# A change to a kernel

A Trainium2 kernel in raw Bass. Each change is traced through the code before it is run; then its result is given, and at the end why.

## The inputs

From the reference program:

~~~python
D_MODEL = 1024
BATCH = 1
SEQ = 512
DEPTH = 1
D_MIX = D_MODEL
DN_WIDTH = D_MIX // 2
DN_HEAD_K = 128
DN_HEAD_V = 128
DN_HEADS = DN_WIDTH // DN_HEAD_V
CONV_WIDTH = 4
CHUNK = 64
DF_WIDTH = D_MIX - DN_WIDTH
DF_HEAD_QK = 64
DF_HEAD_V = 2 * DF_HEAD_QK
DF_HEADS = DF_WIDTH // DF_HEAD_V
Q_BLOCK = 128
EPS = 1e-6
DN_QK = DN_HEADS * DN_HEAD_K
DN_V = DN_HEADS * DN_HEAD_V
DF_QK = DF_HEADS * 2 * DF_HEAD_QK
DF_V = DF_HEADS * DF_HEAD_V
COL_SIZES = (DN_QK, DN_QK, DN_V, DN_V, DN_HEADS, DN_HEADS, DF_QK, DF_QK, DF_V, DF_V)
IN_COLS = sum(COL_SIZES)
COL_OFFSETS = tuple(int(o) for o in np.cumsum(COL_SIZES)[:-1])
N_META = 16
D_FF = 2816
RET_HEADS = 4
RET_DK = 256
RET_DV = 512
RET_CHUNK = 128
ATT_HEADS = 8
ATT_DH = 128
IDX_HEADS = 8
IDX_DH = 64
TOPK_MAX = 256
DSA_QBLOCK = 32
ROPE_THETA = 10000.0
RET_QK = RET_HEADS * RET_DK
RET_V = RET_HEADS * RET_DV
ATT_W = ATT_HEADS * ATT_DH
IDX_Q = IDX_HEADS * IDX_DH
D_IN = sum(IN_SPLITS)
_drawn_inputs = setup_inputs
def setup_inputs(seed=0):
    out = dict(first_inputs(seed))
    for name, value in second_inputs(seed + 1).items():
        if name != "x":
            out[name + "_2"] = value
    return out
def setup_inputs(seed=0):
    import zlib
    import numpy as np
    out = dict(_drawn_inputs(seed))
    spreads = {}
    factors = {'q_gain': 2.765,
     'k_gain': 3.041,
     'lambda_q1': 8.0,
     'lambda_k1': 8.0,
     'lambda_k2': 21.64,
     'df_out_gain': 2.93,
     'ffn1_norm_2': 5.893,
     'mix_norm_2': 4.23,
     'ffn2_norm_2': 7.811,
     'final_norm_2': 8.269,
     'lambda_q2': 3.98}
    for name, (base, spread) in spreads.items():
        noise = np.random.default_rng([zlib.crc32(name.encode()), seed]).standard_normal(out[name].shape)
        drawn = base * np.exp(spread * noise) if base else spread * noise
        out[name] = __import__('jax').numpy.asarray(drawn.astype(out[name].dtype))
    for name, factor in factors.items():
        out[name] = (out[name] * factor).astype(out[name].dtype)
    return out
~~~

## The kernel

This version passes the check below. Parts that the changes do not touch are left out, as marked.

~~~python
from contextlib import ExitStack
import numpy as np
import concourse.bass as bass
from concourse import mybir
F32 = mybir.dt.float32
F32R = mybir.dt.float32r
ALU = mybir.AluOpType
ACT = mybir.ActivationFunctionType
AX = mybir.AxisListType
P = 128
D = 1024
KD = D // P
T = 512
M = 16
TT = M + T
HALF = TT // 2
TQ = slice(M, TT)
NQ = T // P
# ... lines 19 to 39 left out
RING = 4
LO_PIECES = 4
SQUARES_BEFORE_LAST = 1 + 3 * 2 * KD + RET_H * 8
OUT_PARTS = [(0, 2), (2, 4), (4, KD - 1), (KD - 1, KD)]
def results():
    r = []
    add = lambda key, blocks=0: r.append((key, blocks))
    for j in range(12):
        add(("qkv", j), 1)
        if j == 1:
            add(("norm", 0))
# ... lines 51 to 59 stand in the diff
        nonlocal point
        for key in aside_results(point):
            add(key, 4 if key == ("dv", 1) else 1 if key in ASIDE_DENSE else 0)
# ... lines 63 to 94 left out
    assert point == POINTS * NQ
    while point < LAST_POINT:
        aside()
    for i in LATE_HEADS:
        add(("ho", i))
# ... lines 100 to 103 left out
    add(("norm", 2))
# ... lines 105 to 108 left out
    for s in range(IX_STEPS):
        add(("is", 1 + s // 4, s % 4))
# ... lines 111 to 154 left out
    add(("norm", 5))
    return r
def ffn_results(add, i):
    for f in range(KF):
        add(("gate", i, f), 1)
        if f == 0:
            add(("norm", 2 * i - 1))
        add(("up", i, f), 1)
    for d in range(KD):
        if (i, d) == (2, KD - 1):
            add(("down", i, "first half"))
            add(("norm", 4))
# ... lines 167 to 169 left out
POINTS = 18
ASIDE_DENSE = [("dqk", 0), ("dqk", 4)] + [("dz", j) for j in range(4)] + [("dv", 1)] + \
    [("dqk", j + c) for j in range(1, 4) for c in (0, 4)] + [("z", j) for j in range(4)]
DF_START = 2 * POINTS
# ... lines 174 to 176 left out
LAST_POINT = DF_START + 2 * (DF_STEPS - 1) + 8
def aside_units():
    return [(key, u) for key in ASIDE_DENSE for u in range(32 if key[0] == "dv" else 8)]
def dense_points():
    units, points = aside_units(), []
    for count, first, last in STRETCHES:
        share = [SHARE[p % POINTS] for p in range(first, last + 1)]
        for t in range(count):
            p = first + next(i for i in range(len(share)) if sum(share[:i + 1]) * count > t * sum(share))
# ... lines 186 to 194 left out
def aside_blocks(p):
    ends = [at for at, (key, u) in zip(DENSE_POINTS, ASIDE_UNITS) if u % 8 == 7]
    return sum(at < p for at in ends)
# ... lines 198 to 204 stand in the diff
def norm_point(i):
    p = dense_done(("dqk", i)) + 1
    return p + 1 if (p + 1) % POINTS == POINTS - 1 else p
def norm_at(p, stage):
    return [i for i in range(8) if norm_point(i) + stage == p]
def df_at(p, late):
    s, odd = divmod(p - DF_START, 2)
    s -= late
    return s if 0 <= s < DF_STEPS else None
def aside_results(p):
    keys = [k for key in ASIDE_DENSE if dense_done(key) == p for k in ([("dv", 0), key] if key[0] == "dv" else [key])]
    keys += [("hn", 8 + i) for i in norm_at(p, 1)]
    keys += [("ho", i) for i, first in HO_POINT.items() if first + 1 == p]
    if p >= DF_START and (p - DF_START) % 2 == 0:
        for name, late in (("S", 0), ("PT", 2), ("PV", 3)):
            s = df_at(p, late)
            if s is not None:
# ... lines 222 to 227 stand in the diff
TOP_EARLY = range(4, IX_STEPS)
GATES_KEPT = 5
GATE_RS = 1
# ... lines 231 to 235 left out
def att_head(s):
    pair, j, _ = att_step(s)
# ... lines 238 to 242 left out
def projection_units(g):
    units = []
    for key, _ in projection_keys(g):
# ... lines 246 to 259 left out
def fill_places():
    units, complete = {}, {}
    for g in range(ATT_H // 2):
        todo = projection_units(g + 1)
        cost, places, before = sum(u[3] for u in todo), 2 * PAIR_STEPS, 0
        for u in todo:
# ... lines 266 to 268 left out
            if u[0][0] != "ao" and (u is todo[-1] or todo[todo.index(u) + 1][0] != u[0]):
# ... lines 270 to 275 left out
ROTATED = [k for k, _ in RESULTS if k[0] in ("ik", "iq", "aq", "ak")]
TURNED = {k: i + 1 for i, k in enumerate(ROTATED)}
PLACE = {}
FREE = {}
_bank, _count, _main, _delta, _first = {}, {}, 1, 0, 0
for _key, _ in RESULTS:
# ... lines 282 to 285 left out
    elif _key in ASIDE_DENSE:
        _p = {("dv", 1): (2, 2), ("dqk", 4): (0, 1), ("dz", 1): (0, 1), ("dz", 3): (0, 1), ("dqk", 5): (2, 1)}.get(_key, (4, 1))
    elif _key in [("ho", i) for i in LATE_HEADS]:
# ... lines 289 to 291 left out
    elif _key[0] in ("qkv", "ab", "ab_t"):
# ... lines 293 to 299 left out
    elif _key in (("rq", 0, 0), ("rq", 0, 1)):
        _p = (_key[2], 1)
    elif _key[0] in ("aq", "ak", "av", "AS", "AP", "AV"):
# ... lines 303 to 316 left out
    elif _key[0] in ("PT", "PV"):
# ... lines 318 to 334 left out
    elif _key[0] in ("dv", "rv"):
        READY[_key] = ("used", _b + 4)
    elif _key[0] in ("hn", "ho"):
# ... lines 338 to 342 left out
BLOCKS = _b
BLOCKS_PADDED = -(-BLOCKS // RING) * RING
# ... lines 345 to 399 left out
        self.engine, self.sem, self.count, self.last = engine, sem, 0, None
    def own(self, ins):
        self.count += 1
        ins.then_inc(self.sem, 1)
        self.last = (self.sem, self.count)
    def sig(self, ins, sem, value):
        ins.then_inc(sem, 1)
        self.last = (sem, value)
    def sync(self):
        self.engine.wait_ge(*self.last)
def build(nc, w_dram, x_dram, meta_dram, const_dram, small_dram, rot_dram, dec_dram, out_dram):
    with ExitStack() as ctx:
        def sb(name, shape, dt=F32, scope=ctx):
            return scope.enter_context(nc.sbuf_tensor(name, shape, dt))
        def sem(name):
            return ctx.enter_context(nc.semaphore(name))
        w_raw = [sb(f"w_raw{i}", [P, 1024]) for i in range(RING)]
        w_hi = [sb(f"w_hi{i}", [P, 1024], F32R) for i in range(RING)]
        w_lo = [sb(f"w_lo{i}", [P, 1024], F32R) for i in range(RING)]
# ... lines 419 to 422 left out
        square = [sb(f"square{i}", [P, TT]) for i in range(2)]
        rs = [sb(f"rs{i}", [P, TT]) for i in range(2)]
        xt = [sb(f"xt{i}", [P, TT]) for i in range(2)]
# ... lines 426 to 439 left out
        with ExitStack() as scope:
# ... lines 441 to 443 left out
            dqk = fb("dqk", [P, 8, T])
# ... lines 445 to 451 left out
            Sx = [[fb(f"score{i}{c}", [P, T]) for c in range(2)] for i in range(2)]
            Pm = [Sx[i][0] for i in range(2)]
# ... lines 454 to 456 left out
            sums_ = [fb(f"sum{i}", [P, 2]) for i in range(2)]
            ab = fb("ab", [P, NQ, 8])
# ... lines 459 to 467 left out
            lamt = fb("lamt", [P, 8])
# ... lines 469 to 472 left out
        with ExitStack() as mix:
# ... lines 474 to 482 left out
            ga = ya[:GATES_KEPT] + [buffer[:, 0:T] for buffer in (*xt, rs[GATE_RS])]
# ... lines 484 to 520 left out
        s_small = sem("small_loaded")
        s_const = sem("const_loaded")
        s_gain = sem("gains_loaded")
# ... lines 524 to 529 stand in the diff
        s_evac = {p: sem(f"evac_bank{p[0]}_{p[1]}") for p in sorted({(a, b) for a, b, _ in PLACE.values()})}
        s_eps = sem("eps_set")
        s_sq = sem("square_made")
# ... lines 533 to 549 left out
        s_dfp = sem("diff_prob")
        s_dfa = sem("diff_scalar")
# ... lines 552 to 584 left out
        rs0, squares0 = dsz[:, 0, :], [dqk[:, k, :] for k in range(KD)]
# ... lines 586 to 606 left out
        def slot(key):
            bank, n, _ = PLACE[key]
            return psum[bank // 2][:, bank % 2 * 512:(bank % 2 + n) * 512]
# ... lines 610 to 616 left out
        block = ctx.enter_context(nc.Block())
        @block.sync
        def _(sp):
# ... lines 620 to 626 stand in the diff
            with sp.Fori(1, BLOCKS_PADDED // RING) as i:
                for j in range(RING):
                    sp.wait_ge(s_lo, i * (RING * LO_PIECES) + LO_PIECES * (j + 1 - RING))
                    sp.dma_start(w_raw[j][:], w_dram[i, j]).then_inc(s_raw[j], 16)
            for i, (k0, k1) in enumerate(OUT_PARTS):
                sp.wait_ge(s_y, i + 1)
                sp.dma_start(out_dram[:, k0:k1, 0:256], h[:, k0:k1, M:M + 256]).then_inc(s_out, 16)
        @block.scalar
        def _(act):
            A = Own(act, s_a)
            made = {"w": 0, "sq": 0, "rs": 0, "x": 0, "table": None}
            def w_split(upto):
                while made["w"] < min(upto + 1, BLOCKS_PADDED):
                    b = made["w"]
                    act.wait_ge(s_raw[b % RING], 16 * (b // RING + 1))
                    if b >= RING:
                        act.wait_ge(s_used, b - RING + 1)
                    nc.scalar.activation(w_hi[b % RING][:], w_raw[b % RING][:], ACT.Copy).then_inc(s_hi, 1)
                    made["w"] += 1
            def ahead(key, blocks=1):
                w_split(BLOCK[key] + blocks - 1 + RING - 1)
            def squares(srcs):
                for src in srcs:
                    q = made["sq"]
                    if q >= KD + 2:
                        act.wait_ge(s_sqd, q - KD - 1)
                    w = src.shape[-1]
                    nc.scalar.activation(square[q % 2][:, 0:w], src, ACT.Square).then_inc(s_sq, 1)
                    made["sq"] += 1
            def squares_chunk(n):
                q = made["sq"]
                act.wait_ge(s_sqd, q - KD - 1)
                nc.scalar.activation(heads(square[q % 2][:, 0:T]), qkv[:, 0:4, n * P:n * P + P], ACT.Square).then_inc(s_sq, 1)
                made["sq"] += 1
            def rsqrt(key, scale, w):
                r = made["rs"]
                if made["table"] != LN_EXP:
                    nc.scalar.preload_act_table_set(LN_EXP)
                    made["table"] = LN_EXP
                if r >= 2:
                    act.wait_ge(s_rsd, r - 1)
                wait_result(act, key)
                if w == T:
                    src, dst = slot(key)[:, 0:T], rs0 if key == ("norm", 0) else rs[r % 2][:, 0:T]
                else:
                    src = slot(key)[:].rearrange("p (a c) -> p a c", a=2)[:, :, 0:HALF]
                    dst = rs[r % 2][:].rearrange("p (a c) -> p a c", a=2)
                A.sig(nc.scalar.activation(dst, src, ACT.Ln, bias=eps[:, 0:1], scale=scale), *evac_at(key))
                A.sync()
                A.sig(nc.scalar.activation(dst, dst, ACT.Exp, scale=-0.5), s_rs, r + 1)
                made["rs"] += 1
            def x_high(n, k0=0, c0=0, dst=x_hi):
                for k in range(k0, k0 + n):
                    m = made["x"]
                    act.wait_ge(s_xt, m + 1)
                    o = dst[:, k, c0:TT] if dst is x_hi else dst[:, k, :]
                    A.sig(nc.scalar.activation(o, xt[m % 2][:, c0:TT], ACT.Copy), s_xhi, m + 1)
                    made["x"] += 1
# ... lines 685 to 688 left out
            def ffn(i, c0):
# ... lines 690 to 694 left out
                def w_next(b, g, per):
                    b += RING - 1
                    act.wait_ge(s_raw[b % RING], g * (16 * per // RING) + 16 * (b // RING + 1))
                    act.wait_ge(s_used, g * per + (b - RING + 1))
                    nc.scalar.activation(w_hi[b % RING][:], w_raw[b % RING][:], ACT.Copy).then_inc(s_hi, 1)
                made["table"] = None
                def pair(g, first):
                    for j in range(2):
                        gk = ("gate", i, first + j)
                        w_next(b0 + 2 * (first + j), g, 4)
                        s_, v = evac_in(gk, g)
                        act.wait_ge(s_, v)
                        nc.scalar.activation(square[j][:, 0:width], square[j][:, 0:width], ACT.Silu).then_inc(s_fsilu, 1)
                        w_next(b0 + 2 * (first + j) + 1, g, 4)
                        act.wait_ge(s_xt, g * 2 + (m0 + first + j + 1))
                        nc.scalar.activation(f_hi[:, g * 2 + (first + j), c0:TT], xt[j][:, c0:TT], ACT.Copy).then_inc(s_xhi, 1)
                pair(0, 0)
                with act.Fori(0, KF // 2 - 1) as g:
# ... lines 713 to 717 left out
                if i == 1:
                    for j in range(KD + 1):
                        if j < KD:
                            w_split(b1 + 3 * j + RING - 1)
                        if j:
                            wait_evac(act, ("down", i, j - 1))
                            nc.scalar.activation(x_hi[:, j - 1, :], h[:, j - 1, :], ACT.Copy, scale=sml("mix_gain", j - 1)).then_inc(s_uhi, 1)
                        if j < KD:
                            w_split(b1 + 3 * j + 2 + RING - 1)
                else:
                    for j in range(KD - 1):
                        w_split(b1 + 3 * j + 3 + RING - 1)
                        act.wait_ge(s_acc, SQUARES_BEFORE_LAST + 2 * j + 1)
                        nc.scalar.activation(h[:, j, TQ], h[:, j, TQ], ACT.Copy, scale=sml("final_gain", j)).then_inc(s_gained, 1)
                    w_split(BLOCKS_PADDED - 1)
# ... lines 733 to 736 left out
            for i in range(4):
                act.dma_start(h[:, 2 * i:2 * i + 2, TQ], x_dram[:, 2 * i:2 * i + 2]).then_inc(s_x[i], 16)
# ... lines 739 to 742 left out
            made["table"] = LN_EXP
            act.wait_ge(s_gain, 16)
            for k in range(KD):
# ... lines 746 to 754 stand in the diff
            rsqrt(("norm", 0), 1.0 / D, T)
            made["table"] = None
            srcs = [qkv[:, j, :] for j in range(8)]
            for j in range(8):
# ... lines 759 to 762 left out
                if j >= 3:
                    x_high(1, j - 3, M)
            ahead(("qkv", 8))
            x_high(1, 5, M)
            A.sync()
# ... lines 768 to 778 stand in the diff
            A.own(nc.scalar.activation(beta[:], ab[:, :, 0:4], ACT.Exp, scale=-1.0))
            A.sync()
            A.own(nc.scalar.activation(tA[:], tA[:], ACT.Ln, bias=1.0))
# ... lines 782 to 785 left out
            w_split(BLOCK[ASIDE_DENSE[0]] + RING - 1)
            act.wait_ge(s_df, 1)
            wait_result(act, ("lam",))
            A.sig(nc.scalar.activation(lamt[:, 2:4], slot(("lam",))[:, 0:2], ACT.Exp), *evac_at(("lam",)))
# ... lines 790 to 792 left out
                A.sig(ins, s_da, da[0])
            point = [FIRST_POINT]
# ... lines 795 to 801 stand in the diff
                        if name == "dv":
                            for i in range(2):
                                wait_result(act, ("dv", i))
                                A.sig(nc.scalar.activation(dv[:, 2 * i:2 * i + 2, :].rearrange("p a c -> p (a c)"),
                                                           slot(("dv", i))[:, :], ACT.Copy), *evac_at(("dv", i)))
                            continue
                        wait_result(act, key)
                        src, dst = slot(key)[:, 0:T], (dsz if name == "dz" else dqk)[:, j % 8, :]
                        if name == "z":
# ... lines 811 to 831 stand in the diff
                    A.own(nc.scalar.activation(dsz[:, j, :], dsz[:, j, :], ACT.Silu))
# ... lines 833 to 838 stand in the diff
                if s is not None:
                    n, i = s % NQ, s % 2
                    w = (n + 1) * P
                    act.wait_ge(s_df, 2 + s)
# ... lines 843 to 848 stand in the diff
                    key = ("PT", e // NQ, e % NQ)
                    if e:
                        wait_result(act, ("PV", (e - 1) // NQ, (e - 1) % NQ))
                    wait_result(act, key)
                    A.sig(nc.scalar.activation(PTs[:, 0:w], slot(key)[:, 0:w], ACT.Copy), *evac_at(key))
# ... lines 854 to 857 left out
            for n in range(NQ):
# ... lines 859 to 862 left out
                for _ in range(3):
                    aside()
                for l in range(5):
                    wait_result(act, ("Z", n, l))
                    A.sig(nc.scalar.activation(Z[:].rearrange("p h c -> p (h c)"), slot(("Z", n, l))[:, 0:T], ACT.Copy), *evac_at(("Z", n, l)))
# ... lines 868 to 870 left out
                A.sig(nc.scalar.activation(u[:].rearrange("p h c -> p (h c)"), slot(("u", n))[:, 0:T], ACT.Copy), *evac_at(("u", n)))
                for _ in range(4):
                    aside()
                wait_result(act, ("o", n))
                A.sig(nc.scalar.activation(qkv[:, 0:4, n * P:n * P + P], heads(slot(("o", n))[:, 0:T]), ACT.Copy), *evac_at(("o", n)))
# ... lines 876 to 881 left out
            squares([dqk[:, 3, :]])
            rsqrt(("ho", 3), 1.0 / P, T)
            for i in (4, 5, 6):
                x_high(1, i, M, mixed_hi)
            rsqrt(("ho", 7), 1.0 / P, T)
            made["table"] = None
            for j in range(4):
# ... lines 889 to 891 left out
                if j:
                    x_high(1, j - 1, M, mixed_hi)
            for i in (3, 7):
                x_high(1, i, M, mixed_hi)
            for j in range(KD):
                ahead(("wo", j))
                if j:
                    x_high(1, j - 1)
# ... lines 900 to 922 left out
            for j in range(4):
# ... lines 924 to 926 left out
                if j == 0:
                    act.wait_ge(s_turned, TURNED[("ik",)])
                    nc.scalar.activation(ik[0:64, :], ik[64:128, :], ACT.Copy).then_inc(s_ik, 1)
            def pack(at):
                for c, part in ((0, x2_hi), (16, x2_hi), (32, x2_lo)):
                    nc.scalar.activation(xm[:, :, c:c + 16], part[:, :, at:at + 16], ACT.Copy).then_inc(s_xm, 1)
# ... lines 933 to 1064 left out
            for j in range(KD):
                ahead(("mx", j))
                if j:
                    x_high(1, j - 1, M)
            x_high(1, KD - 1, M)
            ffn(2, M)
            for a in range(2):
                key = ("norm", 4 + a)
# ... lines 1073 to 1085 left out
        def _(dve):
            V = Own(dve, s_v)
            made = {"rs": 0, "x": 0, "acc": 0}
            def split(makers, c0=0, k0=0, hi=x_hi, lo=x_lo, ks=None):
                d0 = c0 if hi is x_hi else 0
                ks = ks or range(k0, k0 + len(makers))
                def low(m, k):
                    dve.wait_ge(s_xhi, m + 1)
                    V.sig(nc.vector.tensor_tensor(lo[:, k, d0:], xt[m % 2][:, c0:TT],
                                                  hi[:, k, d0:].bitcast(F32), ALU.subtract), s_xlo, m + 1)
                for i, maker in enumerate(makers):
# ... lines 1097 to 1099 left out
                    maker(xt[m % 2][:, c0:TT], m)
                    made["x"] += 1
                    if i:
                        low(m - 1, ks[i - 1])
                low(made["x"] - 1, ks[-1])
# ... lines 1105 to 1113 left out
            def few(name, key, scale, dst):
                wait_result(dve, key)
                V.sync()
                V.sig(nc.vector.tensor_tensor(dst[0:8, 0:T], slot(key)[0:8, 0:T], scale[0:8], ALU.mult), s_few, {"ab": 1, "iw": 2}[name])
                if name == "ab":
# ... lines 1119 to 1124 stand in the diff
                    dve.wait_ge(s_x[k // 2], 16)
# ... lines 1126 to 1135 stand in the diff
            def normed(k):
                m = made["x"]
                if m >= 2:
                    V.sync()
                V.sig(nc.vector.scalar_tensor_tensor(xt[m % 2][:, M:TT], h[:, k, TQ], sml("norm_gain", k), rs0, ALU.mult, ALU.mult),
                      s_xt, m + 1)
                made["x"] += 1
            def normed_low(k):
                dve.wait_ge(s_xhi, k + 1)
                V.sig(nc.vector.tensor_tensor(x_lo[:, k, M:TT], xt[k % 2][:, M:TT], x_hi[:, k, M:TT].bitcast(F32), ALU.subtract),
                      s_xlo, k + 1)
            def head_norm(i):
# ... lines 1148 to 1152 left out
                else:
                    t = dqk[:, i - 8, :]
# ... lines 1155 to 1160 left out
            V.own(nc.vector.tensor_tensor(lamt[0:64, 0:1], sml("lq1")[0:64], sml("lk1")[0:64], ALU.mult))
            V.sig(nc.vector.tensor_tensor(lamt[0:64, 1:2], sml("lq2")[0:64], sml("lk2")[0:64], ALU.mult), s_df, 1)
# ... lines 1163 to 1209 left out
            V.own(nc.vector.reciprocal(beta[:], beta[:]))
# ... lines 1211 to 1225 left out
            def head_scaled(i, dst):
                r = made["rs"]
                dve.wait_ge(s_rs, r + 1)
                V.sig(nc.vector.scalar_tensor_tensor(dst, dqk[:, i - 4, :], sml("df_gain"), rs[r % 2][:, 0:T], ALU.mult, ALU.mult),
# ... lines 1230 to 1237 left out
            def aside():
                p = point[0]
                point[0] += 1
                for i in norm_at(p, 3):
                    head_norm(8 + i)
                for i, first in HO_POINT.items():
                    if p == first + 3 and i < 4:
                        chunk_scaled(i)
                    elif p == first + 3:
# ... lines 1247 to 1265 stand in the diff
                    w = (n + 1) * P
                    key = ("S", j, n)
                    if s >= 2:
                        wait_result(dve, ("PT", (s - 2) // NQ, (s - 2) % NQ))
                    wait_result(dve, key)
                    for c in range(2):
                        ins = nc.vector.tensor_tensor_reduce(Sx[i][c][:, 0:w], slot(key)[:, c * 512:c * 512 + w],
                                                             K("causal")[:, T - w:T], 1.0, NEG, ALU.add, ALU.max, mx[i][:, c:c + 1])
# ... lines 1274 to 1279 stand in the diff
                    key = ("PV", j, n)
                    wait_result(dve, key)
                    V.sig(nc.vector.tensor_copy(dqk[:, j, n * P:n * P + P], slot(key)[:, 0:P]), *evac_at(key))
# ... lines 1283 to 1290 left out
            for n in range(NQ):
                tok = slice(n * P, n * P + P)
                if n == 1:
                    V.sync()
                    wait_evac(dve, ("lam",))
                    V.own(nc.vector.scalar_tensor_tensor(lamt[:, 4:5], lamt[:, 2:3], LAMBDA_INIT, lamt[:, 3:4], ALU.add, ALU.subtract))
                    V.sync()
                    V.own(nc.vector.tensor_scalar(lamt[:, 5:6], lamt[:, 4:5], -1.0, None, ALU.mult))
                wait_result(dve, ("gcb", n))
                V.sync()
                V.own(nc.vector.tensor_tensor(DTt[:], heads(slot(("gcb", n))[:, 0:T]), per_token(sm[:, 0, n, :]), ALU.subtract))
# ... lines 1302 to 1422 left out
            def ffn(i, c0):
# ... lines 1424 to 1426 left out
                norm = rs[r % 2][:, 0:TT - c0]
                b0, m0 = BLOCK[("gate", i, 0)], made["x"]
                wide, f0 = c0 == 0, (i - 1) * KF
                def pair(g, first):
                    for j in range(2):
# ... lines 1432 to 1446 left out
                        nc.vector.tensor_tensor(f_lo[:, g * 2 + f, c0:TT], xt[j][:, c0:TT],
                                                f_hi[:, g * 2 + f, c0:TT].bitcast(F32), ALU.subtract).then_inc(s_xlo, 1)
# ... lines 1449 to 1479 left out
                for j in range(KD - 1 if i == 2 else KD):
                    down(("down", i, j), j, 0, w)
                    if i == 1:
                        dve.wait_ge(s_uhi, KD + j + 1)
                        nc.vector.scalar_tensor_tensor(x_lo[:, j, :], h[:, j, :], sml("mix_gain", j), x_hi[:, j, :].bitcast(F32),
                                                       ALU.mult, ALU.subtract).then_inc(s_ulo, 1)
# ... lines 1486 to 1490 left out
                def out_part(a, i):
                    k0, k1 = OUT_PARTS[i]
                    part = h[:, k0:k1, M + a * 256:M + a * 256 + 256]
                    norm = rs[0][:, a * 256:a * 256 + 256]
# ... lines 1495 to 1734 left out
            def merge(j):
                def maker(dst, m):
                    wait_evac(dve, ("gr", j))
                    V.sync()
                    V.sig(nc.vector.tensor_tensor(yr[:, j, :], yr[:, j, :], square[j % 2][:, 0:T], ALU.mult), s_gate, j + 1)
# ... lines 1740 to 1747 left out
        def _(pe):
# ... lines 1749 to 1753 left out
            def mm(out, lhsT, rhs, start, stop):
                return nc.tensor.matmul(out, lhsT, rhs, start=start, stop=stop)
            def mm3(out, a, b, start, stop):
                mm(out, a[0], b[0], start, False)
                mm(out, a[1], b[0], False, False)
                return mm(out, a[0], b[1], False, stop)
            def sums(key, n, w, ones="ones"):
# ... lines 1761 to 1767 stand in the diff
                        for a in range(2):
                            m = mm(ps[:, a * 512:a * 512 + HALF], K(ones), square[q % 2][:, a * HALF:a * HALF + HALF], i == 0, i == n - 1)
                    m.then_inc(s_sqd, 1)
                    done["sq"] += 1
                assert READY[key] == ("summed", done["sq"])
            def total(key, n, w):
# ... lines 1774 to 1776 left out
                if w == T:
                    m = mm(ps[:, 0:T], K("ones"), square[1][:, 0:T], True, True)
                else:
                    for a in range(2):
                        m = mm(ps[:, a * 512:a * 512 + HALF], K("ones"), square[1][:, a * HALF:a * HALF + HALF], True, True)
                m.then_inc(s_res, 1)
            def dense(key, parts, x=(x_hi, x_lo), made_before=None, order=range(KD), made=s_xlo):
                ps = begin(key)
                b = BLOCK[key]
                if b:
                    pe.wait_ge(s_lo, LO_PIECES * (b + 1))
                w = (w_hi[b % RING], w_lo[b % RING])
                for i, k in enumerate(order):
                    if made_before is not None:
                        pe.wait_ge(made, made_before + i + 1)
                    if b == 0:
                        pe.wait_ge(s_lo, k * LO_PIECES // KD + 1)
                    for o0, c0, c1 in parts:
                        m = mm3(ps[:, o0:o0 + c1 - c0], (w[0][:, k * P:k * P + P], w[1][:, k * P:k * P + P]),
                                (x[0][:, k, c0:c1], x[1][:, k, c0:c1]), i == 0, i == KD - 1)
# ... lines 1797 to 1802 stand in the diff
                if j == 1:
                    pe.wait_ge(s_const, 16)
                    pe.wait_ge(s_acc, 1)
                    mm(begin(("norm", 0))[:, 0:T], K("ones"), squares0[0], True, True).then_inc(s_res, 1)
# ... lines 1807 to 1809 left out
            def few_t(name, count, src):
                pe.wait_ge(s_few, count)
                ps = begin((name + "_t",))
                for n in range(NQ):
# ... lines 1814 to 1822 stand in the diff
            ps = begin(("lam",))
            mm(ps[:, 0:2], K("ones")[0:64], lamt[0:64, 0:2], True, True).then_inc(s_res, 1)
# ... lines 1825 to 1830 left out
            def aside():
                p = point[0]
                point[0] += 1
                for key, u in [unit for at, unit in zip(DENSE_POINTS, ASIDE_UNITS) if at == p]:
# ... lines 1835 to 1839 left out
                    if u % 8 == 0:
                        pe.wait_ge(s_lo, LO_PIECES * (b + 1))
                    w = (w_hi[b % RING], w_lo[b % RING])
                    if key[0] == "dv":
                        k, n = divmod(u, 4)
                        tk, ww = slice(M + n * P, M + n * P + P), slice(k % 2 * 512, k % 2 * 512 + 512)
                        m = mm3(slot(("dv", n // 2))[:, n % 2 * 512:n % 2 * 512 + 512], (x_hi[:, k, tk], x_lo[:, k, tk]),
                                (w[0][:, ww], w[1][:, ww]), k == 0, k == KD - 1)
                    else:
                        k = u
                        m = mm3(slot(key)[:, 0:T], (w[0][:, k * P:k * P + P], w[1][:, k * P:k * P + P]),
                                (x_hi[:, k, TQ], x_lo[:, k, TQ]), k == 0, k == KD - 1)
                    if u % 8 == 7:
                        m.then_inc(s_used, 1)
                for i in norm_at(p, 1):
                    sums(("hn", 8 + i), 1, T, "ones64")
                for i, first in HO_POINT.items():
                    if p == first + 1:
                        sums(("ho", i), 1, T)
                if p < DF_START or (p - DF_START) % 2:
                    return
                s = df_at(p, 0)
                if s is not None:
                    j, n = s // NQ, s % NQ
                    ps = begin(("S", j, n))
                    for c in range(2):
                        r = slice(64 * c, 64 * c + 64)
                        m = mm(ps[:, c * 512:c * 512 + (n + 1) * P], dqk[r, j, n * P:n * P + P], dqk[r, 4 + j, 0:(n + 1) * P], True, True)
                    m.then_inc(s_res, 1)
                e = df_at(p, 2)
                if e is not None:
                    j, n, i = e // NQ, e % NQ, e % 2
                    pe.wait_ge(s_dfp, e + 1)
# ... lines 1873 to 1948 left out
            def out_part(j, first, last):
                key, b = ("wo", j), BLOCK[("wo", j)]
                if first == 0:
                    begin(key)
                    pe.wait_ge(s_lo, LO_PIECES * (b + 1))
# ... lines 1954 to 1969 left out
            def ffn(i, parts):
# ... lines 1971 to 1974 left out
                def pair(g, first):
                    for j in range(4):
# ... lines 1977 to 1982 left out
                        pe.wait_ge(s_lo, g * (4 * LO_PIECES) + LO_PIECES * (b + 1))
# ... lines 1984 to 1997 left out
                def down(j, g, key, parts, used=True, beside=None):
# ... lines 1999 to 2003 left out
                    for q in range(3):
# ... lines 2005 to 2007 left out
                        pe.wait_ge(s_lo, g * (12 * LO_PIECES) + LO_PIECES * (b + 1))
# ... lines 2009 to 2036 left out
                down(KD - 1, 0, ("down", i, "first half"), [(0, M, middle)], False).then_inc(s_res, 1)
                down(KD - 1, 0, ("down", i, KD - 1), [(0, middle, TT)], True, beside)
                half_sum(1, True)
            def few_rows(out, k, w):
                low = lambda: mm(out[0:M], xm[:, k, 0:M], w[1], False, False)
# ... lines 2042 to 2045 left out
            def wide(keys):
                sl = [begin(k) for k in keys]
                b = BLOCK[keys[-1]]
                for i in range(4):
                    pe.wait_ge(s_lo, LO_PIECES * (b + i + 1))
# ... lines 2051 to 2070 left out
            def att_out(j, first, last):
                key, b = ("ao", j), BLOCK[("ao", j)]
                if first == 0:
                    begin(key)
                    pe.wait_ge(s_lo, LO_PIECES * (b + 1))
# ... lines 2076 to 2082 left out
            def unit(key, n, k, _):
# ... lines 2084 to 2086 left out
                if key[0] != "av":
# ... lines 2088 to 2090 left out
                    if k == 0:
                        begin(key)
                        pe.wait_ge(s_lo, LO_PIECES * (b + 1))
# ... lines 2094 to 2102 left out
                if n == 0:
                    pe.wait_ge(s_lo, LO_PIECES * (b + 1))
# ... lines 2105 to 2171 left out
            for hd in range(RET_H):
# ... lines 2173 to 2179 left out
                for kt in range(NQ + 1):
                    ps = begin(("rs", hd, kt))
                    keys = slice(kt * P, min(kt * P + P, TT))
# ... lines 2183 to 2192 left out
                for d in range(4):
                    ps = begin(("ry", hd, d))
                    for kt in range(NQ):
                        v = slice(d * P, d * P + P)
                        mm3(ps[:, T - RET_WIDTHS[kt]:T], (rv[:, kt, v], rv_lo[:, kt, v]), (ret_scores(rst_hi, kt), ret_scores(rst_lo, kt)),
                            kt == 0, False)
                    m = mm(ps[:, T - M:T], rvm[0:M, d * P:d * P + P], rstm[0:M, 0:M], False, True)
# ... lines 2200 to 2204 left out
                for j in range(KD):
# ... lines 2206 to 2208 left out
                    pe.wait_ge(s_lo, LO_PIECES * (b + 1))
                    w = (w_hi[b % RING], w_lo[b % RING])
# ... lines 2211 to 2218 left out
            for j in range(KD):
                dense(("mx", j), [(0, 0, T)], x=(merged_hi, merged_lo), made_before=xlo[0] if j == 0 else None)
            xlo[0] += KD
# ... lines 2222 to 2234 stand in the diff
    blocks = []
    def cols(w):
        k = w.shape[0]
# ... lines 2238 to 2249 left out
    for name, j in ASIDE_DENSE:
        if name == "dv":
            wide(w_in[:, o[8]:o[9]])
        else:
            at = {"dqk": o[6], "dz": o[9], "z": o[3]}[name] + j * P
# ... lines 2255 to 2349 left out
~~~

## The check

Each version is built for the chip and then run in the instruction-level simulator with its race detector on. The run must end, and the outputs must be finite and agree with the reference within bounds. A version can fail by a data race, a semaphore race, a deadlock, NaN or inf, wrong values, a read of memory that it has not written, or a refusal by the build. The simulator fills memory that was never written with NaN and refuses most reads of bytes that still belong to an earlier tile.

## Change 1, to the kernel above

~~~diff
--- before.py
+++ after.py
@@ -51,9 +51,9 @@
         for i in norms_after(j):
             add(("hn", i))
     add(("ab",), 1)
-    add(("ab_t",))
     for i in norms_after(12):
         add(("hn", i))
+    add(("ab_t",))
     add(("lam",))
     point = FIRST_POINT
     def aside():
@@ -198,7 +198,7 @@
 for _j in range(4):
     assert dense_done(("dqk", 4 + _j)) + 5 < DF_START + 8 * _j
 assert dense_done(("dv", 1)) + 1 < DF_START
-HO_POINT = {**{n: POINTS * (n + 1) + 2 for n in range(NQ - 1)}, **{4 + j: DF_START + 8 * j + 14 for j in range(3)}}
+HO_POINT = {**{n: POINTS * (n + 1) + 2 for n in range(NQ - 1)}, **{4 + j: DF_START + 8 * j + 15 for j in range(3)}}
 LATE_HEADS = [3, 7]
 SILU_POINT = {23 + 2 * j: j for j in range(4)}
 HEADS_OUT = [4, 5, 6, 0, 1, 2, 3, 7]
@@ -222,6 +222,8 @@
                 keys.append((name, s // NQ, s % NQ))
     return keys
 IX_STEPS = (NQ - 1) * 4
+SQUARES_VECTOR = 4
+WARMING = 4
 ATT_STEPS = ATT_H * NQ
 PAIR_STEPS = 2 * NQ
 TOP_ROUNDS = K_TOP // 8
@@ -524,6 +526,9 @@
         s_x = [sem(f"x_loaded{i}") for i in range(4)]
         s_raw = [sem(f"w_raw_loaded{i}") for i in range(RING)]
         s_hi = sem("w_hi_made")
+        s_half = sem("first_half_block_loaded")
+        s_halfhi = sem("first_half_block_hi_made")
+        s_warm = sem("warming_tile_set")
         s_lo = sem("w_lo_made")
         s_used = sem("w_block_used")
         s_res = sem("result_ready")
@@ -620,7 +625,10 @@
             for j in range(RING):
                 if j:
                     sp.wait_ge(s_x[min(j + 1, 3)], 16)
-                sp.dma_start(w_raw[j][:], w_dram[0, j]).then_inc(s_raw[j], 16)
+                    sp.dma_start(w_raw[j][:], w_dram[0, j]).then_inc(s_raw[j], 16)
+                else:
+                    sp.dma_start(w_raw[0][:, 0:512], w_dram[0, 0, :, 0:512]).then_inc(s_half, 16)
+                    sp.dma_start(w_raw[0][:, 512:1024], w_dram[0, 0, :, 512:1024]).then_inc(s_raw[0], 16)
             sp.dma_start(const[:, CAUSAL:N_KEPT], const_dram[:, CAUSAL:N_KEPT]).then_inc(s_small, 16)
             sp.dma_start(const1[:], const_dram[:, N_KEPT:N_CONST]).then_inc(s_small, 16)
             sp.dma_start(h[:, :, 0:M], meta_dram).then_inc(s_small, 16)
@@ -746,9 +754,16 @@
                 if k % 2 == 0:
                     act.wait_ge(s_x[k // 2], 16)
                 nc.scalar.activation(mixed_hi[:, k, :], h[:, k, TQ], ACT.Copy, scale=sml("norm_gain", k)).then_inc(s_uhi, 1)
-                if k % 2:
-                    w_split(k // 2 - 1 if k > 1 else 0)
-            for k in range(KD):
+                if k == 0:
+                    act.wait_ge(s_half, 16)
+                    nc.scalar.activation(w_hi[0][:, 0:512], w_raw[0][:, 0:512], ACT.Copy).then_inc(s_halfhi, 1)
+                elif k == 1:
+                    act.wait_ge(s_raw[0], 16)
+                    nc.scalar.activation(w_hi[0][:, 512:1024], w_raw[0][:, 512:1024], ACT.Copy).then_inc(s_hi, 1)
+                    made["w"] = 1
+                elif k == KD - 1:
+                    w_split(2)
+            for k in range(SQUARES_VECTOR, KD):
                 nc.scalar.activation(squares0[k], h[:, k, TQ], ACT.Square).then_inc(s_sq, 1)
             made["sq"] = KD
             act.wait_ge(s_eps, 1)
@@ -768,11 +783,11 @@
             squares(srcs[0:2])
             for j in range(9, 13):
                 ahead(("qkv", j) if j < 12 else ("ab",))
-                if j < 11:
-                    x_high(1, j - 3, M)
                 for i in norms_after(j):
                     rsqrt(("hn", i), 1.0, T)
                     squares(srcs[i + 2:i + 3])
+                if j < 11:
+                    x_high(1, j - 3, M)
             w_split(BLOCK[ASIDE_DENSE[0]] + RING - 2)
             act.wait_ge(s_g, 1)
             A.own(nc.scalar.activation(tA[:], tA[:], ACT.Exp, scale=-1.0))
@@ -795,7 +810,8 @@
             def aside():
                 p = point[0]
                 point[0] += 1
-                chains(p)
+                prob_copy(p)
+                rsqrts(p)
                 for key in ASIDE_DENSE:
                     if dense_done(key) == p:
                         name, j = key
@@ -811,21 +827,25 @@
                             src, dst = src.rearrange("p (a t) -> p a t", a=2), sz[:, :, j, :]
                         A.sig(nc.scalar.activation(dst, src, ACT.Copy), *evac_at(key))
                 w_split(BLOCK[ASIDE_DENSE[0]] + aside_blocks(p + 1) + RING - 1)
-            def chains(p):
-                for i in norm_at(p, 0):
-                    A.sync()
-                    squares([dqk[:, i, :]])
+                all_squares(p)
+                exps(p)
+            def rsqrts(p):
                 for i in norm_at(p, 2):
                     rsqrt(("hn", 8 + i), 1.0 / 64, T)
                 for i, first in HO_POINT.items():
-                    if p == first and i < 4:
+                    if p == first + 2:
+                        rsqrt(("ho", i), 1.0 / P, T)
+            def all_squares(p):
+                for i in norm_at(p, -1):
+                    A.sync()
+                    squares([dqk[:, i, :]])
+                for i, first in HO_POINT.items():
+                    if p == first - 1 and i < 4:
                         A.sync()
                         squares_chunk(i)
-                    elif p == first:
+                    elif p == first - 1:
                         wait_evac(act, ("PV", i - 4, NQ - 1))
                         squares([dqk[:, i - 4, :]])
-                    elif p == first + 2:
-                        rsqrt(("ho", i), 1.0 / P, T)
                 if p in SILU_POINT:
                     made["table"] = None
                     j = SILU_POINT[p]
@@ -833,6 +853,7 @@
                     if j == 3:
                         A.sync()
                         act.sem_inc(s_silu, 1)
+            def exps(p):
                 if p < DF_START or (p - DF_START) % 2 == 0:
                     return
                 s = df_at(p, 0)
@@ -843,6 +864,9 @@
                     for c in range(2):
                         A.sig(nc.scalar.activation(Sx[i][c][:, 0:w], Sx[i][c][:, 0:w], ACT.Exp, bias=mx[i][:, c:c + 1],
                                                    accum_out=sums_[i][:, c:c + 1]), s_dfa, 2 * s + c + 1)
+            def prob_copy(p):
+                if p < DF_START or (p - DF_START) % 2 == 0:
+                    return
                 e = df_at(p, 2)
                 if e is not None:
                     w = (e % NQ + 1) * P
@@ -1119,6 +1143,7 @@
                     V.sync()
                     dve.sem_inc(evac_at(key)[0], 1)
             V.sig(nc.vector.memset(eps[:], EPS), s_eps, 1)
+            V.sig(nc.vector.memset(square[0][:, 0:T], 0.0), s_warm, 1)
             dve.wait_ge(s_gain, 16)
             for k in range(KD):
                 if k % 2 == 0:
@@ -1126,10 +1151,12 @@
                 dve.wait_ge(s_uhi, k + 1)
                 nc.vector.scalar_tensor_tensor(mixed_lo[:, k, :], h[:, k, TQ], sml("norm_gain", k), mixed_hi[:, k, :].bitcast(F32),
                                                ALU.mult, ALU.subtract).then_inc(s_ulo, 1)
+                if 0 <= k - 3 < SQUARES_VECTOR:
+                    V.own(nc.vector.tensor_tensor(squares0[k - 3], h[:, k - 3, TQ], h[:, k - 3, TQ], ALU.mult))
             for k in range(1, KD):
-                dve.wait_ge(s_sq, k + 1)
-                if k > 1:
-                    V.sync()
+                if k >= SQUARES_VECTOR:
+                    dve.wait_ge(s_sq, k + 1 - SQUARES_VECTOR)
+                V.sync()
                 ins = nc.vector.tensor_tensor(squares0[0], squares0[0], squares0[k], ALU.add)
                 V.own(ins) if k < KD - 1 else V.sig(ins, s_acc, 1)
             made["acc"] = 1
@@ -1247,19 +1274,6 @@
                         head_scaled(i, dqk[:, i - 4, :])
                 if p < DF_START or (p - DF_START) % 2 == 0:
                     return
-                e = df_at(p, 1)
-                if e is not None:
-                    j, n, i = e // NQ, e % NQ, e % 2
-                    w = (n + 1) * P
-                    dve.wait_ge(s_dfa, 2 * e + 2)
-                    V.own(nc.vector.reciprocal(sums_[i][:], sums_[i][:]))
-                    V.sync()
-                    V.own(nc.vector.tensor_scalar(sums_[i][:, 1:2], sums_[i][:, 1:2], lamt[:, 5:6], None, ALU.mult))
-                    V.sync()
-                    V.own(nc.vector.tensor_scalar(Sx[i][1][:, 0:w], Sx[i][1][:, 0:w], sums_[i][:, 1:2], None, ALU.mult))
-                    V.sync()
-                    V.sig(nc.vector.scalar_tensor_tensor(Pm[i][:, 0:w], Sx[i][0][:, 0:w], sums_[i][:, 0:1], Sx[i][1][:, 0:w],
-                                                         ALU.mult, ALU.add), s_dfp, e + 1)
                 s = df_at(p, 0)
                 if s is not None:
                     j, n, i = s // NQ, s % NQ, s % 2
@@ -1274,6 +1288,19 @@
                         V.own(ins) if c == 0 else V.sig(ins, *evac_at(key))
                     V.sync()
                     V.sig(nc.vector.tensor_scalar(mx[i][:], mx[i][:], -1.0, None, ALU.mult), s_df, 2 + s)
+                e = df_at(p, 1)
+                if e is not None:
+                    j, n, i = e // NQ, e % NQ, e % 2
+                    w = (n + 1) * P
+                    dve.wait_ge(s_dfa, 2 * e + 2)
+                    V.own(nc.vector.reciprocal(sums_[i][:], sums_[i][:]))
+                    V.sync()
+                    V.own(nc.vector.tensor_scalar(sums_[i][:, 1:2], sums_[i][:, 1:2], lamt[:, 5:6], None, ALU.mult))
+                    V.sync()
+                    V.own(nc.vector.tensor_scalar(Sx[i][1][:, 0:w], Sx[i][1][:, 0:w], sums_[i][:, 1:2], None, ALU.mult))
+                    V.sync()
+                    V.sig(nc.vector.scalar_tensor_tensor(Pm[i][:, 0:w], Sx[i][0][:, 0:w], sums_[i][:, 0:1], Sx[i][1][:, 0:w],
+                                                         ALU.mult, ALU.add), s_dfp, e + 1)
                 e = df_at(p, 3)
                 if e is not None:
                     j, n = e // NQ, e % NQ
@@ -1761,7 +1788,7 @@
                 ps = begin(key)
                 for i in range(n):
                     q = done["sq"]
-                    pe.wait_ge(s_sq, KD + q + 1)
+                    pe.wait_ge(s_sq, KD - SQUARES_VECTOR + q + 1)
                     if w == T:
                         m = mm(ps[:, 0:T], K(ones), square[q % 2][:, 0:T], i == 0, i == n - 1)
                     else:
@@ -1797,6 +1824,9 @@
                 m.then_inc(s_used, 1)
             SEQ = [(0, M, TT)]
             ALL = [(0, 0, HALF), (512, HALF, TT)]
+            pe.wait_ge(s_warm, 1)
+            for _ in range(WARMING):
+                mm(slot(("norm", 0))[:, 0:T], square[0][:, 0:P], square[0][:, 0:T], True, True)
             unscaled = (mixed_hi, mixed_lo)
             for j in range(12):
                 dense(("qkv", j), [(0, 0, T)], unscaled, made_before=0 if j == 0 else None, made=s_ulo)
@@ -1814,9 +1844,9 @@
                     m = nc.tensor.transpose(ps[:, n * 8:n * 8 + 8], src[0:8, n * P:n * P + P], const[0:8, 0:8])
                 m.then_inc(s_res, 1)
             dense(("ab",), [(0, 0, T)], unscaled)
-            few_t("ab", 1, xt[0])
             for i in norms_after(12):
                 sums(("hn", i), 1, T)
+            few_t("ab", 1, xt[0])
             pe.wait_ge(s_xlo, KD)
             pe.wait_ge(s_small, 48)
             pe.wait_ge(s_df, 1)
@@ -2222,13 +2252,21 @@
             ffn(2, SEQ)
         @block.gpsimd
         def _(pool):
-            with pool.Fori(0, BLOCKS_PADDED // RING) as i:
+            def low(j, p):
+                piece = slice(p * 1024 // LO_PIECES, (p + 1) * 1024 // LO_PIECES)
+                nc.gpsimd.tensor_tensor(w_lo[j][:, piece], w_raw[j][:, piece], w_hi[j][:, piece].bitcast(F32),
+                                        ALU.subtract).then_inc(s_lo, 1)
+            pool.wait_ge(s_halfhi, 1)
+            for j in range(RING):
+                for p in range(LO_PIECES):
+                    if j or p == LO_PIECES // 2:
+                        pool.wait_ge(s_hi, j + 1)
+                    low(j, p)
+            with pool.Fori(1, BLOCKS_PADDED // RING) as i:
                 for j in range(RING):
                     pool.wait_ge(s_hi, i * RING + (j + 1))
                     for p in range(LO_PIECES):
-                        piece = slice(p * 1024 // LO_PIECES, (p + 1) * 1024 // LO_PIECES)
-                        nc.gpsimd.tensor_tensor(w_lo[j][:, piece], w_raw[j][:, piece], w_hi[j][:, piece].bitcast(F32),
-                                                ALU.subtract).then_inc(s_lo, 1)
+                        low(j, p)
 def stream(inp):
     z = np.zeros
     w_in, w_out = inp["w_in"][0], inp["w_out"][0]
~~~

### Trace

1. The diff, hunk by hunk.
- `results()`: `("ab_t",)` goes after the `hn` keys of `norms_after(12)`.
- `HO_POINT` for heads 4..6: +14 becomes +15.
- New constants `SQUARES_VECTOR = 4`, `WARMING = 4`.
- Semaphores `s_half`, `s_halfhi`, `s_warm`.
- sp: block 0 loads as two 512-column halves.
- act prologue: block 0 converted in halves; squares only for k = 4..7.
- act: `x_high` after `rsqrt`/`squares` for j = 9, 10.
- act `aside`: `prob_copy`, `rsqrts`, evacuations, `all_squares`, `exps`; squares one point earlier.
- DVE: memset of `square[0]`, four squares, changed waits; the probability block follows the score block.
- PE: `sums` offset, four warming matmuls, `few_t` later.
- pool: first ring trip unrolled.

2. Block 0. The first DMA fills `w_raw[0][:, 0:512]` with `s_half` 16, the second columns 512..1023 with `s_raw[0]` 16. Act waits each before its copy and raises `s_halfhi` 1, then `s_hi` 1. Pool after `s_halfhi` runs pieces p = 0, 1 (columns 0..511); p = 2 waits `s_hi >= 1`. For j = 1..3, each piece waits `s_hi >= j + 1`. No piece reads beyond its converted half.

3. Counts after that: 16 increments of `s_lo` from the unrolled trip; the loop from i = 1, j = 0 waits `s_hi >= 5`. sp at i = 1, j = 0 waits `s_lo >= 4`, so all four pieces are done before `w_raw[0]` is overwritten. `s_raw[0]` reaches 32 for block 4, where `w_split` waits 16*(4//4+1) = 32. PE in block 0 waits `k * 4 // 8 + 1`: k = 3 needs 2, columns 384..511, covered by piece 1. `made["w"] = 1` then `w_split(2)` converts 1 and 2, the same end as before.

4. DVE squares. `0 <= k - 3 < 4` gives k = 3..6, squaring h tiles 0..3, whose `s_x[0]` and `s_x[1]` were waited at k = 0 and 2. Their bytes are `dqk` tiles 0..3; act writes 4..7. Accumulation: k = 1..3 use `V.sync()` on the last own, the square made at k = 6. k = 4 waits `s_sq >= 1`, act's square 4; k = 7 waits 4. The chain stays on `V.own`, so every read of `squares0[0]` follows its write. All operands are fp32 SBUF.

5. `s_sq` is now 4 after the prologue. The first `sums` has q = 0 and waits 8-4+0+1 = 5, the first later square. Act keeps `made["sq"] = 8`, and its reuse wait `s_sqd >= q - 9` is in summed squares, so unaffected: q = 10 waits 1. Is the four-count also needed elsewhere? `total` has its wait left out; the printed ready values use `s_acc` or `s_sqd`, not `s_sq`.

6. Warming. PE waits `s_warm` 1, so `square[0]` is zero, not NaN. It writes the `("norm", 0)` slot before any other matmul; the later norm matmul has start=True. Act first overwrites `square[0]` at q = 8 with no `s_sqd` wait. Is that a race with the warming reads? Before it, `rsqrt(("norm", 0))` calls `wait_result`, on a matmul issued after the four, and the Trainium skill's tensor engine page says matmuls complete in program order. That wait orders it, and the memset too.

7. `x_high` moved. At j = 9, act does `rsqrt` of that j's heads, then `x_high(1, 6, M)`. Could `rsqrt` wait for DVE work behind `normed_low(6)`, which needs `s_xhi >= 7`? r = 1 has no `s_rsd` wait; r = 2 needs `s_rsd >= 1`. Where DVE raises that first value (lines 1163-1209) and how many heads `norms_after(9)` holds are left out. `x_high(5)` precedes the loop, so `normed(7)` can be issued without `x_high(6)`. No cycle is printed, but the point stays open.

8. `ab_t` moved. `results()` and PE move together. PE's sum of the last head needs its square, which act makes after an earlier head's `rsqrt`. DVE's place for the `ab_t` copy is left out; act needs `s_g` only after its whole loop. `xt[0]` is still read by the transpose, and later writers are unseen. No contradiction appears.

9. Points. Stage -1: `norm_point - 1` is at least `dense_done`, and in each `aside` the evacuation copies precede `all_squares`, with `A.sync()` between. PE sums at stage 1, act `rsqrt` at 2, DVE at 3. For heads 0..2, squares come at 19, 37, 55, after `o` of chunks 0..2, again behind `A.sync()`. Heads 4..6: square at DF_START + 8j + 14 = 50, 58, 66; DVE evacuates the last PV at +13. Sums at 52, 60, 68; `rsqrt` 53, 61, 69; DVE 54, 62, 70, below the last point 74. Squares and sums shift equally, so FIFO order agrees, and three squares are never outstanding in these places: a third waits a sum issued by then.

10. `ho` sums are now at even points, ahead of S, PT, PV on PE, matching `aside_results`. Act at the following odd point does `prob_copy` before `rsqrts`. Suspicion: if `ho` shares a bank with S, PT or PV, PE would wait for the `ho` evacuation while act waits for PT or PV, a deadlock. The placement of `hn`/`ho`, S and PT is left out. With a bank of its own no cycle exists. Nothing printed makes them share.

11. DVE score before probability. At odd point of step s: wait PT(s-2), whose PE wait is `s_dfp >= s-1`, signalled at the previous odd point. Then S(s), then prob(s-1) waits `s_dfa >= 2s`, from act's exps of the previous odd point. For s = 0, 1 there is no PT wait; s = 2 needs prob(0), done in step 1; s = 15 needs PT(13). At the end, s is None and prob(15) still runs. `Sx`, `sums_`, `mx` of s and s-1 differ in parity. `exps(s)` overwrites `sums_[i]` after `s_df`, which follows PT(s-2) and so prob(s-2). The order closes.

12. Act odd point: `prob_copy(s-2)` waits PV(s-3) and PT(s-2), both issued at the preceding even point; PV(s-3) needs the earlier copy into `PTs`, so the overwrite is ordered. `exps(s)` then waits DVE's S(s), which needs PT(s-2), not this copy. No cycle.

13. Weighing. No printed line yields a race, an unset read or a wrong value. Riskiest new access is act's overwrite of `square[0]` after the warming reads, closed by `wait_result(act, key)` in `rsqrt`. What remains is a possible deadlock from unseen bank placement or DVE order. The forecast is a pass, with deadlock as the main alternative.

Verdict before the run: it passes the check (chance of passing: 71 in 100).

### Result

The version passed the check. It also gave the right result on a Trainium2 chip.

## Why change 1 passed

A near version failed with a semaphore race:

~~~text
SemaphoreRace: DVE (I-2303) waits for semaphore $131 square_made >= 4, which can be met by DVE (I-2288) (incremented it to 1), DVE (I-2292) (incremented it to 2), DVE (I-2295) (incremented it to 3), DVE (I-2299) (incremented it to 4) and also by Activation (I-140) (incremented it to 5), Activation (I-141) (incremented it to 6), Activation (I-142) (incremented it to 7), Activation (I-143) (incremented it to 8): on hardware the wait may pass after either.
~~~

From that version to this one:

~~~diff
--- before.py
+++ after.py
@@ -1153,8 +1153,8 @@
                                                ALU.mult, ALU.subtract).then_inc(s_ulo, 1)
                 if 0 <= k - 3 < SQUARES_VECTOR:
-                    V.sig(nc.vector.tensor_tensor(squares0[k - 3], h[:, k - 3, TQ], h[:, k - 3, TQ], ALU.mult), s_sq, k - 2)
+                    V.own(nc.vector.tensor_tensor(squares0[k - 3], h[:, k - 3, TQ], h[:, k - 3, TQ], ALU.mult))
             for k in range(1, KD):
                 if k >= SQUARES_VECTOR:
-                    dve.wait_ge(s_sq, k + 1)
+                    dve.wait_ge(s_sq, k + 1 - SQUARES_VECTOR)
                 V.sync()
                 ins = nc.vector.tensor_tensor(squares0[0], squares0[0], squares0[k], ALU.add)
@@ -1789,5 +1789,5 @@
                 for i in range(n):
                     q = done["sq"]
-                    pe.wait_ge(s_sq, KD + q + 1)
+                    pe.wait_ge(s_sq, KD - SQUARES_VECTOR + q + 1)
                     if w == T:
                         m = mm(ps[:, 0:T], K(ones), square[q % 2][:, 0:T], i == 0, i == n - 1)
~~~

The easiest place to break was the first sum of squares, now made by two engines. In the passing version the DVE squares use `V.own`, which increments only `s_v`; in the printed lines `s_sq` rises only on Activation. So `dve.wait_ge(s_sq, k + 1 - SQUARES_VECTOR)` waits 1..4 for k = 4..7, each met by one known Activation square, and `V.sync()` waits on DVE's own count. PE's first wait is 8 - 4 + 0 + 1 = 5, the first square after the prologue.

The near version signalled the DVE squares with `V.sig(..., s_sq, k - 2)`. That set `V.last` to (`s_sq`, 4), so the `V.sync()` before the first add waited for `square_made >= 4`. Four DVE increments meet it, but so do Activation's four alone, or a mix, before DVE's squares are complete. The message names exactly this: I-2288, I-2292, I-2295, I-2299 against I-140 to I-143. The rule comes from the message: a wait must not be satisfiable by an increment that it does not count and that is ordered neither after the wait nor after the increments it counts. PE's `KD - SQUARES_VECTOR + q + 1` is the matching recount, not the reported fault. The near version was stopped by the checker; its behaviour on a chip is not run.

The trace in hindsight. The forecast was right. Steps 4 and 5 decided it, putting the DVE chain on `V.own` and recounting `s_sq` to 4, though neither asked whether two engines could raise one semaphore.

Step 4, "k = 1..3 use `V.sync()` on the last own, the square made at k = 6": only k = 1 does; k = 2 and 3 sync on the previous add. Step 5, "the printed ready values use `s_acc` or `s_sqd`": the printed ones are `("used", ...)` and `("summed", ...)`, and the lines that tie them to semaphores are left out. Step 9, "Squares and sums shift equally": heads 4..6 keep squares at 50, 58, 66 while sums move from 51, 59, 67 to 52, 60, 68; the others move squares one point earlier and keep their sums. Step 10, "`ho` sums are now at even points": only heads 4..6; heads 0..2 sum at 21, 39, 57.

Steps 7, 8 and 10 rested on left-out lines; the pass settles their deadlock doubts.

To carry over. When part of an engine's work moves to another engine, check that each semaphore wait, including a helper's self-sync on its last signal, can be met only by the increments it counts, every other one being ordered after the wait or after those, and recount every later wait on that semaphore.
